# A single-sequence network of sparse attention, state-space, feed-forward, convolution and recurrent layers

A Trainium2 kernel in Tile, and a series of changes to it. Each change is traced through the code, then its result is given.

The kernel carries a residual `x_sb` of 256 tokens by 1024 features through its layers. Weights stream in 1024-column chunks from `wst`, and each chunk is split into a high and a low F32R half, so that `mm3` forms a product from three matmuls. Generators queued on `side` (index, attention, state-space, recurrence) are advanced by `tick` within and between the dense projections and finished by `drain`. The eight PSUM banks are shared out by tag: four `mm`, two `sc`, one `tp` and one `o`. Semaphores between the engines and the reuse of slots follow from the recorded accesses to each tile.

## The inputs

The reference program's inputs, by name, type and shape:

~~~text
x: float32 [1, 256, 1024]
norm1_g: float32 [1, 1024]
w_in: float32 [1, 1024, 11512]
dsa_q_norm: float32 [1, 64]
dsa_k_norm: float32 [1, 64]
nsa_q_norm: float32 [1, 64]
nsa_k_norm: float32 [1, 3, 64]
nsa_cmp_pos: float32 [1, 2, 32, 64]
nsa_cmp_w: float32 [1, 2, 32, 64, 64]
ssd_conv_w: float32 [1, 4, 3072]
ssd_conv_b: float32 [1, 3072]
ssd_dt_bias: float32 [1, 32]
ssd_a_log: float32 [1, 32]
ssd_d: float32 [1, 32]
ssd_norm_g: float32 [1, 2048]
w_br_dsa: float32 [1, 1024, 1024]
w_br_nsa: float32 [1, 1024, 1024]
w_br_ssd: float32 [1, 2048, 1024]
w_out: float32 [1, 1024, 1024]
norm2_g: float32 [1, 1024]
w_ff1: float32 [1, 1024, 4096]
w_ff2: float32 [1, 4096, 1024]
norm_even_2: float32 [1, 1024]
w_in_even_2: float32 [1, 1024, 5120]
conv_a_w_2: float32 [1, 31, 1024]
conv_a_b_2: float32 [1, 1024]
ln_a_g_2: float32 [1, 1024]
ln_a_b_2: float32 [1, 1024]
pool_w_2: float32 [1, 4, 256, 256]
pool_b_2: float32 [1, 4, 256]
pool_scale_2: float32 [1, 1024]
w_out_even_2: float32 [1, 2048, 1024]
norm_odd_2: float32 [1, 1024]
w_in_odd_2: float32 [1, 1024, 3072]
conv_c_w_2: float32 [1, 4, 1536]
conv_c_b_2: float32 [1, 1536]
w_rg_2: float32 [1, 12, 128, 128]
b_rg_2: float32 [1, 1536]
w_ig_2: float32 [1, 12, 128, 128]
b_ig_2: float32 [1, 1536]
lru_lambda_2: float32 [1, 1536]
w_out_odd_2: float32 [1, 1536, 1024]
final_norm_2: float32 [1024]
~~~

## The kernel

This version passes the check below. Parts that the changes do not touch are left out, as marked.

~~~python
from collections import deque
from contextlib import ExitStack
import numpy as np
import concourse.bass as bass
import concourse.tile as tile
from concourse import mybir
import concourse._compat as _compat
def _quiet(msg, *args, **kwargs):
    pass
_compat.warn_once_per_call_stack = _quiet
try:
    bass._b.log.warn_once_per_call_stack = _quiet
except Exception:
    pass
_compat.log.warn_once_per_call_stack = _quiet
F32 = mybir.dt.float32
F32R = mybir.dt.float32r
BF = mybir.dt.bfloat16
I32 = mybir.dt.int32
AF = mybir.ActivationFunctionType
OP = mybir.AluOpType
AX = mybir.AxisListType
P = 128
T = 256
D = 1024
BIG = -1e30
EPS = 1e-6
EPS_LN = 1e-5
_O = {}
# ... lines 30 to 34 left out
def _r(name, a, b):
    return np.arange(_O[name] + a, _O[name] + b)
XTOK = [("dv", 64), ("iw", 8), ("vs", 128), ("vw", 128), ("ng", 48), ("sdt", 32)]
XO = {}
# ... lines 39 to 42 left out
NX = _off
SLOT_HEADS = [j + 8 * s for j in range(8) for s in range(2)]
# ... lines 45 to 57 left out
CH = 1024
def pack_weights(i):
    out = []
    def w_chunk(m, cols):
        out.append(m[:, cols].reshape(8, P, P).transpose(1, 0, 2).reshape(P, CH))
    def x_chunks(m, cols, nk=8):
        n = len(cols)
        for k in range(0, nk, 2):
            b = np.zeros((P, 2, 512), np.float32)
            b[:, :, :n] = m[k * P:(k + 2) * P][:, cols].reshape(2, P, n).transpose(1, 0, 2)
            out.append(b.reshape(P, CH))
    def o_chunks(m):
        for k in range(m.shape[0] // P):
            out.append(m[k * P:(k + 1) * P])
# ... lines 72 to 115 left out
FF_LAG = 3
VEC = {}
def _vec_layout():
    o = 0
    for n, w in (("scw", 96), ("scb", 24), ("sng", 16), ("dk", 1), ("dq", 1), ("nq", 1), ("nk", 3), ("pos", 32),
                 ("caw", 248), ("cab", 8), ("lng", 8), ("lnb", 8), ("pb", 8), ("psc", 8),
                 ("ccw", 48), ("ccb", 12), ("brg", 12), ("big", 12), ("lam", 12)):
        VEC[n] = (o, o + w)
        o += w
    return o
NVEC = _vec_layout()
def pack_vec(i):
    v = np.zeros((P, NVEC), np.float32)
    def put(n, a):
        v[:, VEC[n][0]:VEC[n][1]] = a
    order = list(range(16, 24)) + list(range(16))
    tiles = lambda a: a.reshape(-1, P).T
    cw = i["ssd_conv_w"][0].reshape(4, 24, P)[:, order]
    put("scw", cw.transpose(2, 1, 0).reshape(P, 96))
    put("scb", i["ssd_conv_b"][0].reshape(24, P)[order].T)
    put("sng", tiles(i["ssd_norm_g"][0]))
    for n, a in (("dk", i["dsa_k_norm"][0]), ("dq", i["dsa_q_norm"][0]), ("nq", i["nsa_q_norm"][0])):
        put(n, np.concatenate([a, a])[:, None])
    put("nk", np.concatenate([i["nsa_k_norm"][0]] * 2, axis=1).T)
    put("pos", i["nsa_cmp_pos"][0].reshape(2, 16, 2, 64).transpose(2, 3, 0, 1).reshape(P, 32))
    put("caw", i["conv_a_w_2"][0].reshape(31, 8, P).transpose(2, 1, 0).reshape(P, 248))
    for n, a in (("cab", "conv_a_b_2"), ("lng", "ln_a_g_2"), ("lnb", "ln_a_b_2"), ("pb", "pool_b_2"),
                 ("psc", "pool_scale_2"), ("ccb", "conv_c_b_2"), ("brg", "b_rg_2"), ("big", "b_ig_2"),
                 ("lam", "lru_lambda_2")):
        put(n, tiles(i[a][0]))
    put("ccw", i["conv_c_w_2"][0].reshape(4, 12, P).transpose(2, 1, 0).reshape(P, 48))
    return v
ROWS = ["norm1_g", "norm2_g", "norm_even_2", "norm_odd_2", "final_norm_2"]
def pack_rows(i):
    g = np.stack([i[n].reshape(D) for n in ROWS])
    s = np.stack([i[n].reshape(32) for n in ("ssd_dt_bias", "ssd_a_log", "ssd_d")]).reshape(1, 96)
    return g, s
def pack_small(i):
    cw = i["nsa_cmp_w"][0].reshape(2, 16, P, 64).transpose(0, 2, 1, 3)
    cw = np.concatenate([np.concatenate([cw[0], cw[0]], axis=2).reshape(P, 2048), cw[1].reshape(P, 1024)], axis=1)
    pw = i["pool_w_2"][0].reshape(4, 2, P, 256).transpose(2, 0, 1, 3).reshape(P, 2048)
    rg = i["w_rg_2"][0].transpose(1, 0, 2).reshape(P, 1536)
    ig = i["w_ig_2"][0].transpose(1, 0, 2).reshape(P, 1536)
    return cw, pw, rg, ig
CON = {}
def _con_layout():
    o = 0
    for n, w in (("id", 128), ("tri", 128), ("cm", 128), ("bo", 128), ("bo2", 2),
                 ("va", 32), ("vm", 32), ("rc", 64)):
        CON[n] = (o, o + w)
        o += w
    return o
NCON = _con_layout()
def consts():
    c = np.zeros((P, NCON), np.float32)
    def put(n, a):
        c[:, CON[n][0]:CON[n][1]] = a
    r = np.arange(P)
    put("id", np.eye(P))
    put("tri", r[:, None] <= r[None, :])
    put("cm", np.where(r[None, :] > r[:, None], BIG, 0.0))
    put("bo", (r[:, None] // 64) == (r[None, :] // 64))
    put("bo2", ((r[:, None] // 64) == np.arange(2)[None, :]) / 64.0)
    t = np.arange(2)[None, :, None] * P + r[:, None, None]
    n = np.arange(16)[None, None, :]
    vis = (16 * n + 31 <= t) & (n < 15)
    put("va", np.where(vis, 0.0, BIG).reshape(P, 32))
    put("vm", vis.reshape(P, 32))
    rc = np.stack([1.0 / np.minimum(np.arange(1, 17), w) for w in (2, 4, 8, 16)])
    put("rc", np.broadcast_to(rc.reshape(1, 64), (P, 64)))
    return c
def body(tc, x, wst, vec, gains, rows, con, cmpw, poolw, rgw, igw, out, dbg=None):
    nc = tc.nc
    PE, V, A, G, SY = nc.tensor, nc.vector, nc.scalar, nc.gpsimd, nc.sync
    nch = wst.shape[0]
    with ExitStack() as ctx:
        pool = lambda name, bufs, **k: ctx.enter_context(tc.tile_pool(name=name, bufs=bufs, **k))
        cst = pool("cst", 1)
        wp = pool("wp", 4)
        act = pool("act", 1)
        sm = pool("sm", 2)
        psum = pool("ps", 1, space=bass.MemoryType.PSUM)
        def dump(name, ap):
            if dbg and name in dbg:
                d = dbg[name]
                if ap.dtype == F32R:
                    ap = ap.bitcast(F32)
                SY.dma_start(d, ap)
        WB, RB, LOOK = 4, 4, 2
        raw, spl = {}, {}
        shapes = {}
        st = {"load": 0, "split": 0, "get": 0, "lo": 0}
        def shape_of(c):
            return shapes.get(c, (1, CH))
        def load_to(c):
            while st["load"] <= min(c, nch - 1):
                i = st["load"]
                t = wp.tile([P, CH], F32, name="raw", tag="raw", bufs=RB)
                SY.dma_start(t, wst[i])
                raw[i] = t
                st["load"] += 1
        lo_pool = {"n": 0, "of": 1}
        def split_to(c):
            while st["split"] <= min(c, nch - 1):
                i = st["split"]
                load_to(i)
                h = wp.tile([P, CH], F32R, name="whi", tag="whi", bufs=WB)
                l = wp.tile([P, CH], F32R, name="wlo", tag="wlo", bufs=WB)
                w = raw.pop(i)
                A.activation(h, w, AF.Copy)
                st["lo"] += lo_pool["n"]
                if st["lo"] >= lo_pool["of"]:
# ... lines 228 to 234 left out
        def chunk(nk):
            c = st["get"]
            split_to(c + LOOK)
            st["get"] += 1
            h, l = spl.pop(c)
            v = lambda t: t.rearrange("p (k n) -> p k n", k=nk)
            return v(h), v(l)
        side = deque()
        later = deque()
        def tick(n=1):
            for _ in range(len(later)):
                later.popleft()()
            for _ in range(n):
                while side:
                    try:
                        next(side[0])
                        break
                    except StopIteration:
                        side.popleft()
        def drain(upto=None):
            while later:
                later.popleft()()
            while side and (upto is None or upto in side):
                try:
                    next(side[0])
                except StopIteration:
                    side.popleft()
        rate = {"n": 1}
        con_t = cst.tile([P, NCON], F32, name="con_t")
        vec_t = cst.tile([P, NVEC], F32, name="vec_t")
        row_t = cst.tile([P, 96], F32, name="row_t")
        x_sb = cst.tile([P, 2, D], F32, name="x_sb")
        for m in range(2):
            SY.dma_start(x_sb[:, m], x[m * P:(m + 1) * P])
        A.dma_start(con_t, con)
        def gain(i):
            g = act.tile([P, D], F32, name="gain", tag="gain")
            A.dma_start(g, gains[i:i + 1].to_broadcast([P, D]))
            return g
        g_next = gain(0)
        load_to(2)
        A.dma_start(vec_t, vec)
        A.dma_start(row_t, rows.to_broadcast([P, 96]))
        C = lambda n: con_t[:, CON[n][0]:CON[n][1]]
        ident = C("id")
        tri = C("tri")
        def vv(n, i=0, h=slice(0, P)):
            return vec_t[h, VEC[n][0] + i:VEC[n][0] + i + 1]
        idb = cst.tile([P, P], BF, name="idb")
        cmb = cst.tile([P, P], BF, name="cmb")
        smb = cst.tile([P, P], BF, name="smb")
        trr = cst.tile([P, P], F32R, name="trr")
        ones = cst.tile([P, P], F32, name="ones")
        V.tensor_copy(idb, ident)
        V.tensor_copy(cmb, C("cm"))
        V.tensor_scalar(smb, tri, -1.0, -BIG, op0=OP.add, op1=OP.mult)
        V.tensor_copy(trr, C("tri"))
        G.memset(ones, 1.0)
        def f8(i):
            return act.tile([P, 2048], F32, name=f"f{i}", tag=f"f{i}")
        def f9(i):
            return act.tile([P, 2304], F32, name=f"f{i}", tag=f"f{i}")
        def yt():
            return act.tile([P, 8, T], F32R, name="yT", tag="yT", bufs=4)
        def t2(dt=F32):
            return act.tile([P, 512], dt, name="t2", tag="t2", bufs=6)
        def g4():
            return act.tile([P, D], F32, name="g4", tag="g4", bufs=2)
        nsm = {}
        def s(w, tag, dt=F32, bufs=1):
            return sm.tile([P, w], dt, name=tag, tag=tag, bufs=bufs)
        mm_ps = lambda n=512: psum.tile([P, n], F32, name="mm", tag="mm", bufs=4)
        sc_ps = lambda: psum.tile([P, 512], F32, name="sc", tag="sc", bufs=2)
        tp_ps = lambda: psum.tile([P, 512], F32, name="tp", tag="tp", bufs=1)
        o_ps = lambda: psum.tile([P, 512], F32, name="o", tag="o", bufs=1)
        def rsqrt(xa, w, tag):
            y = s(w, tag + "y")
            a = s(40, "nwa")[:, 0:w]
            h = s(40, "nwh", I32)[:, 0:w]
            V.tensor_scalar(h, xa.bitcast(I32), 1, None, op0=OP.logical_shift_right)
            V.tensor_scalar(y.bitcast(I32), h, -1, 1597463007, op0=OP.mult, op1=OP.add)
            for _ in range(3):
                V.scalar_tensor_tensor(a, y, -0.5, y, op0=OP.mult, op1=OP.mult)
                V.tensor_tensor(a, a, xa, op=OP.mult)
                V.scalar_tensor_tensor(y, a, 1.5, y, op0=OP.add, op1=OP.mult)
            return y
        def split_act(src, hi, lo, scale=None, eng=None):
            if scale is None:
                A.activation(hi, src, AF.Copy)
                (eng or V).tensor_tensor(lo, src, hi.bitcast(F32), op=OP.subtract)
            else:
                A.activation(hi, src, AF.Copy, scale=scale)
                V.scalar_tensor_tensor(lo, src, scale, hi.bitcast(F32), op0=OP.mult, op1=OP.subtract)
        def mm3(ps, ah, al, bh, bl, first, last):
            PE.matmul(ps, lhsT=ah, rhs=bh, start=first, stop=False)
            PE.matmul(ps, lhsT=ah, rhs=bl, start=False, stop=False)
            PE.matmul(ps, lhsT=al, rhs=bh, start=False, stop=last)
        def w_tile(ps, xh, xl, ntick=1):
            wh, wl = chunk(8)
            for k in range(8):
                mm3(ps, wh[:, k], wl[:, k], xh[:, k], xl[:, k], k == 0, k == 7)
                if k == 3:
                    tick(rate["n"])
# ... lines 338 to 350 left out
        def o_chunk(ps, ah, al, first, last):
            wh, wl = chunk(2)
            for m in range(2):
                r = slice(m * P, m * P + P)
                for h in range(2):
                    mm3(ps[2 * m + h], ah[:, r], al[:, r], wh[:, h], wl[:, h], first, last)
        def rms_stats(m, w=D):
            junk = g4()
            ssq = s(1, "ssq")
            A.activation(junk, x_sb[:, m], AF.Square, accum_out=ssq)
            V.tensor_scalar(ssq, ssq, 1.0 / w, EPS, op0=OP.mult, op1=OP.add)
            return rsqrt(ssq, 1, "rn")
        def norm_T(gt, nxt):
            hh = act.tile([P, 8, T], F32R, name="hh", tag="hh")
            hl = act.tile([P, 8, T], F32R, name="hl", tag="hl")
            for m in range(2):
                rs = rms_stats(m)
                for h in range(2):
# ... lines 369 to 375 left out
                    d = (slice(None), slice(4 * h, 4 * h + 4), slice(m * P, m * P + P))
                    split_act(pv, hh[d], hl[d])
            g = gain(nxt)
            return hh, hl, g
        def to_T(src, hi, lo, k0, m, ps=None, eng=None):
            ps = ps if ps is not None else tp_ps()
            for k in range(4):
                PE.transpose(ps[:, k * P:k * P + P], src[:, k * P:k * P + P], ident)
            pv = ps.rearrange("p (k t) -> p k t", k=4)
            d = (slice(None), slice(k0, k0 + 4), slice(m * P, m * P + P))
            split_act(pv, hi[d], lo[d])
        hh, hl, g_next = norm_T(g_next, 1)
        hk = lambda k: hh[:, k]
# ... lines 389 to 393 left out
        ksw = act.tile([P, 512], F32, name="ksw", tag="btok").rearrange("p (i t) -> p i t", i=2)
# ... lines 395 to 399 left out
        def q_evac(ps, dst, key, j):
            A.activation(dst, ps, AF.Copy)
            sq = act.tile([P, T], F32, name="sq", tag="sq", bufs=2)
            A.activation(sq, ps, AF.Square)
            def stats():
                tp = tp_ps()
                for m in range(2):
                    PE.matmul(tp[:, 2 * m:2 * m + 2], lhsT=sq[:, m * P:m * P + P], rhs=C("bo2"),
                              start=True, stop=True)
                V.tensor_scalar(ssq_q[key][:, :, 2 * j:2 * j + 2], tp[:, 0:4].rearrange("p (m s) -> p m s", m=2),
                                EPS, None, op0=OP.add)
            later.append(stats)
        def stat_tile(key, w):
            t = s(2 * w, "ssq_" + key, bufs=1)
            ssq_q[key] = t.rearrange("p (m w) -> p m w", m=2)
            return t
        ssn = stat_tile("n", 20)
        ssd_ = stat_tile("d", 18)
        for i in range(4):
            ps = mm_ps(T)
            w_tile(ps, hh, hl)
            if i < 2:
                A.activation(kv_raw[:, i * T:(i + 1) * T], ps, AF.Copy)
            else:
                q_evac(ps, ksw[:, i - 2], "n", 6 + i)
# ... lines 425 to 445 left out
        for i in range(2):
# ... lines 447 to 449 left out
            for g in range(2):
                V.tensor_tensor(blk[i][:, :, g, 0:15], src[:, :, g],
                                pos[:, :, None].to_broadcast([P, 16, 15]), op=OP.add)
        for j in range(8):
            ps = mm_ps(T)
# ... lines 455 to 457 left out
        xt = act.tile([P, 2, NX], F32, name="xt", tag="xt")
        ps = x_group(hk, lk, 8, NX)
        XS = lambda n, w: slice(XO[n], XO[n] + w)
        for m in range(2):
            A.activation(xt[:, m], ps[m][:, :NX], AF.Copy)
            A.activation(xt[:, m, XS("ng", 48)], ps[m][:, XS("ng", 48)], AF.Sigmoid)
        gate = [xt[:, m, XS("ng", 48)].rearrange("p (b h) -> p b h", b=3) for m in range(2)]
# ... lines 465 to 478 left out
        def attention(qT, rqv, jobs):
            n = len(jobs)
            PT, PB, O = {}, {}, {}
# ... lines 482 to 528 left out
        def causal(ps, m):
            PE.matmul(ps[:, :, m * P:m * P + P], lhsT=idb, rhs=cmb[:, None, :].to_broadcast([P, 2, P]),
                      start=False, stop=True)
        yTn, yTnl = yt(), yt()
        yTd, yTdl = yt(), yt()
        def nsa():
# ... lines 535 to 584 left out
            for m in range(2):
# ... lines 586 to 619 left out
                for g in range(2):
                    o = o_ps()
                    for b in range(2):
                        PE.matmul(o[:, b * 256:b * 256 + 256],
                                  lhsT=pt[:, (2 * g + b) * P:(2 * g + b + 1) * P], rhs=vbd[g],
                                  start=True, stop=True)
                    V.tensor_tensor(y[m].rearrange("p (j g e) -> p j g e", g=2, e=64)[:, :, g],
                                    o.rearrange("p (j e) -> p j e", j=8),
                                    cf[:, 8 * g:8 * g + 8][:, :, None].to_broadcast([P, 8, 64]), op=OP.mult)
                    yield
            dump("ycmp0", y[0])
            dump("ycmp1", y[1])
            jobs = []
            for m in range(2):
                for b, kz, vo in ((1, kzs, "vs"), (2, kzw, "vw")):
                    sums = s(16, "sums", bufs=4)
                    def vf(si, kb, vo=vo):
                        return xt[:, kb, XO[vo] + si * 64:XO[vo] + si * 64 + 64]
                    def done(m, hf, o, b=b, sums=sums):
                        r = slice(8 * hf, 8 * hf + 8)
                        cf = s(8, "cf")
                        V.reciprocal(cf, sums[:, r])
                        V.tensor_tensor(cf, cf, gate[m][:, b, r], op=OP.mult)
                        tmp = t2()
                        V.tensor_tensor(tmp.rearrange("p (h e) -> p h e", h=8),
                                        o.rearrange("p (h e) -> p h e", h=8),
                                        cf[:, :, None].to_broadcast([P, 8, 64]), op=OP.mult)
                        yy = y[m][:, hf * 512:hf * 512 + 512]
                        G.tensor_tensor(yy, yy, tmp, op=OP.add)
                    for j in range(8):
                        jobs.append((m, j, kz, causal, vf, sums, done))
            yield from attention(qn, rqv, jobs)
            dump("yn0", y[0])
            dump("yn1", y[1])
            for m in range(2):
                for hf in range(2):
# ... lines 656 to 659 left out
        dkr = act.tile([P, 512], F32, name="dkr", tag="cbt")[:, 0:T]
        for i in range(4):
# ... lines 662 to 665 left out
            elif i == 1:
                for r in range(4):
                    A.activation(ikz[r * 32:r * 32 + 32, r], ps[r * 32:r * 32 + 32], AF.Copy)
            else:
                A.activation(iqT[:, i - 2], ps, AF.Copy)
            tick(rate["n"])
        def index():
            for m in range(2):
                nk = P * (m + 1)
                ia = idxa[m][:, :nk]
                for i in range(2):
                    for hp in range(2):
                        ps = sc_ps()[:, :2 * nk].rearrange("p (s k) -> p s k", s=2)
                        PE.matmul(ps, lhsT=iqT[:, i, m * P:m * P + P], rhs=ikz[:, 2 * hp:2 * hp + 2, 0:nk],
                                  start=True, stop=True)
                        rl = t2()[:, :2 * nk].rearrange("p (s k) -> p s k", s=2)
                        A.activation(rl, ps, AF.Relu)
# ... lines 683 to 690 left out
                d = ia[:, m * P:m * P + P]
                V.tensor_tensor(d, d, C("cm"), op=OP.add)
                wk = t2()[:, :nk]
                m8 = s(8, "m8")
                src = ia
                for r in range(8):
                    V.max(out=m8, in_=src)
                    V.match_replace(out=wk, in_to_replace=m8, in_values=src, imm_value=-3e38)
                    src = wk
                    if r % 3 == 2:
                        yield
                V.tensor_scalar(wk, wk, -2e38, BIG, op0=OP.is_gt, op1=OP.mult)
                mb = dmask[m]
                if m:
                    V.tensor_copy(mb[:, 0:P], wk[:, 0:P])
                V.tensor_tensor(mb[:, m * P:m * P + P], wk[:, m * P:m * P + P], C("cm"), op=OP.add)
                yield
        dmask = [cst.tile([P, P * (m + 1)], BF, name=f"dmask{m}") for m in range(2)]
        side.append(index())
        def dsa():
            rqd = rsqrt(ssd_, 36, "rd")
            rqv = rqd.rearrange("p (m w) -> p m w", m=2)
            yield
            k_fold(rqv, 16, dkr, kzd, vv("dk"), vv("dq"), False)
            yield
            jobs = []
            y = [g4(), g4()]
            def mask(ps, m):
                nk = P * (m + 1)
                PE.matmul(ps, lhsT=idb, rhs=dmask[m][:, None, :].to_broadcast([P, 2, nk]),
                          start=False, stop=True)
            def vf(si, kb):
                return xt[:, kb, XO["dv"]:XO["dv"] + 64]
            for m in range(2):
                sums = s(16, "sums", bufs=4)
                def done(m, hf, o, sums=sums):
                    r = slice(8 * hf, 8 * hf + 8)
                    cf = s(8, "cf")
                    V.reciprocal(cf, sums[:, r])
                    V.tensor_tensor(y[m][:, hf * 512:hf * 512 + 512].rearrange("p (h e) -> p h e", h=8),
                                    o.rearrange("p (h e) -> p h e", h=8),
                                    cf[:, :, None].to_broadcast([P, 8, 64]), op=OP.mult)
                for j in range(8):
                    jobs.append((m, j, kzd, mask, vf, sums, done))
            yield from attention(qd_t, rqv, jobs)
            dump("yd0", y[0])
            dump("yd1", y[1])
            for m in range(2):
                for hf in range(2):
# ... lines 740 to 752 left out
        def conv4(dst, ps, w, b):
            A.activation(dst, ps, AF.Identity, bias=b, scale=w(3))
            for sh in range(1, 4):
                V.scalar_tensor_tensor(dst[:, sh:], ps[:, :T - sh], w(3 - sh), dst[:, sh:],
                                       op0=OP.mult, op1=OP.add)
        xbc = []
        for j in range(24):
# ... lines 760 to 766 left out
            if j % 8 == 7:
                A.activation(xbc[-1], xbc[-1], AF.Silu)
                dump(f"xbc{j // 8}", xbc[-1])
            tick(rate["n"])
        drain(dsa_g)
# ... lines 772 to 775 left out
        def ssd_small():
            u = s(64, "dtu", bufs=1)
            uv = u.rearrange("p (m h) -> p m h", m=2)
            V.tensor_tensor(uv, xt[:, :, XS("sdt", 32)], row_t[:, None, 0:32].to_broadcast([P, 2, 32]), op=OP.add)
            e = s(64, "dte", bufs=1)
            V.scalar_tensor_tensor(e, u, -1.0, u, op0=OP.mult, op1=OP.max)
            dt_ = softplus(u, e, 64, "dt")
            an = s(32, "an", bufs=1)
            A.activation(an, row_t[:, 32:64], AF.Exp)
            da = s(64, "da", bufs=1)
            V.scalar_tensor_tensor(da.rearrange("p (m h) -> p m h", m=2), dt_.rearrange("p (m h) -> p m h", m=2), -1.0,
                                   an[:, None, :].to_broadcast([P, 2, 32]), op0=OP.mult, op1=OP.mult)
            tp = tp_ps()
            PE.matmul(tp[:, 0:64], lhsT=tri, rhs=da, start=True, stop=True)
            PE.matmul(tp[:, 64:96], lhsT=ones, rhs=da[:, 0:32], start=True, stop=True)
            nac = s(64, "nac", bufs=1)
            V.tensor_scalar(nac, tp[:, 0:64], -1.0, None, op0=OP.mult)
            eac = s(32, "eac", bufs=1)
            A.activation(eac, tp[:, 32:64], AF.Exp)
            dec = s(32, "dec", bufs=1)
            V.tensor_tensor(dec, tp[:, 64:96], nac[:, 0:32], op=OP.add)
            A.activation(dec, dec, AF.Exp)
            dah = s(64, "dah", F32R)
            dal = s(64, "dal", F32R)
            split_act(da, dah, dal)
            return dt_, dah, dal, nac, eac, dec
        def softplus(u, e, w, tag):
            A.activation(e, e, AF.Exp, scale=-1.0)
            r = s(64, "spr", bufs=1)[:, 0:w]
            z = s(64, "spz", bufs=1)[:, 0:w]
            V.tensor_scalar(r, e, 2.0, None, op0=OP.add)
            V.reciprocal(r, r)
            V.tensor_tensor(z, e, r, op=OP.mult)
            V.tensor_tensor(r, z, z, op=OP.mult)
            V.tensor_scalar(e, r, 2.0 / 17, 2.0 / 15, op0=OP.mult, op1=OP.add)
            for q in (13, 11, 9, 7, 5, 3, 1):
                V.tensor_tensor(e, e, r, op=OP.mult)
                V.tensor_scalar(e, e, 2.0 / q, None, op0=OP.add)
            V.tensor_tensor(e, e, z, op=OP.mult)
            V.scalar_tensor_tensor(e, u, 0.0, e, op0=OP.max, op1=OP.add)
            return e
        def ssd():
            dt_, dah, dal, nac, eac, dec = ssd_small()
            dump("dt", dt_)
            yield
            b3 = lambda a: a[:, :, None].to_broadcast([P, 8, 64])
            v3 = lambda a: a.rearrange("p (h e) -> p h e", h=8)
            btok = act.tile([P, 512], F32, name="btok", tag="btok")
            for m in range(2):
                r = slice(m * P, m * P + P)
                sc = sc_ps()
                for g in range(4):
                    PE.matmul(sc[:, g * P:g * P + P], lhsT=bct[:, g, r], rhs=bct[:, 4 + g, r], start=True, stop=True)
                cbt = act.tile([P, 512], F32, name="cbt", tag="cbt")
                A.activation(cbt, sc, AF.Copy)
                if m == 0:
                    tp = tp_ps()
                    for g in range(4):
                        PE.transpose(tp[:, g * P:g * P + P], bct[:, g, r], ident)
                    A.activation(btok, tp, AF.Copy)
                yield
                for g in range(4):
                    hs = slice(m * 32 + g * 8, m * 32 + g * 8 + 8)
                    h8 = slice(g * 8, g * 8 + 8)
                    tp = tp_ps()
                    for k in range(4):
                        PE.transpose(tp[:, k * P:k * P + P], xst[4 * g + k][:, r], ident)
                    xdt = t2()
                    ys = ysd[m][:, g * 512:g * 512 + 512]
                    V.tensor_tensor(v3(xdt), v3(tp), b3(dt_[:, hs]), op=OP.mult)
                    V.tensor_tensor(v3(ys), v3(tp), b3(row_t[:, 64 + g * 8:72 + g * 8]), op=OP.mult)
                    if m == 0:
                        xdd = t2()
                        G.tensor_tensor(v3(xdd), v3(xdt), b3(dec[:, h8]), op=OP.mult)
                    yield
                    ms = []
                    for q in range(2):
                        sc = sc_ps()
                        s4 = sc.rearrange("p (h i) -> p h i", h=4)
                        PE.matmul(s4, lhsT=idb, rhs=smb[:, None, :].to_broadcast([P, 4, P]), start=True, stop=False)
                        for h in range(4):
                            c = m * 32 + g * 8 + q * 4 + h
                            PE.matmul(s4[:, h], lhsT=dah[:, c:c + 1].to_broadcast([P, P]), rhs=trr,
                                      start=False, stop=False)
                            PE.matmul(s4[:, h], lhsT=dal[:, c:c + 1].to_broadcast([P, P]), rhs=trr,
                                      start=False, stop=h == 3)
                        e = t2()
                        ev = e.rearrange("p (h i) -> p h i", h=4)
                        for h in range(4):
                            c = m * 32 + g * 8 + q * 4 + h
                            A.activation(ev[:, h], s4[:, h], AF.Exp, bias=nac[:, c:c + 1])
                        V.tensor_tensor(ev, ev, cbt[:, None, g * P:g * P + P].to_broadcast([P, 4, P]), op=OP.mult)
                        ms.append(ev)
                        yield
                    if m == 0:
                        sc = sc_ps()
                        PE.matmul(sc, lhsT=btok[:, g * P:g * P + P], rhs=xdd, start=True, stop=True)
                        A.activation(hin[:, g], sc, AF.Copy)
                    else:
                        sc = sc_ps()
                        PE.matmul(sc, lhsT=bct[:, 4 + g, r], rhs=hin[:, g], start=True, stop=True)
                        tmp = t2()
                        V.tensor_tensor(v3(tmp), v3(sc), b3(eac[:, h8]), op=OP.mult)
                        G.tensor_tensor(ys, ys, tmp, op=OP.add)
                    yield
                    o = o_ps()
                    for h in range(8):
                        PE.matmul(o[:, h * 64:h * 64 + 64], lhsT=ms[h // 4][:, h % 4], rhs=xdt[:, h * 64:h * 64 + 64],
                                  start=True, stop=True)
                    V.tensor_tensor(ys, ys, o, op=OP.add)
                    yield
# ... lines 887 to 889 left out
        def gates(h):
            ps = x_group(hk, lk, 8, 512)
            g = g4()
            for m in range(2):
                A.activation(g[:, m * 512:m * 512 + 512], ps[m], AF.Sigmoid)
            tick(rate["n"])
            return g
# ... lines 897 to 911 left out
        drain(ssd_g)
        dump("ys0", ysd[0])
        dump("ys1", ysd[1])
        dump("mix1", mix)
        ssy = s(8, "ssy", bufs=1)
        syh = [yt(), yt()]
        syl = [yt(), yt()]
        def z_side(g):
            for m in range(2):
                for k in range(0, 4, 2):
                    tp = tp_ps()
                    for kk in range(2):
                        c = (4 * g + k + kk) * P
                        PE.transpose(tp[:, kk * P:kk * P + P], ysd[m][:, c:c + P], ident)
                    for kk in range(2):
                        f = 4 * g + k + kk
                        d = (slice(None), f % 8, slice(m * P, m * P + P))
                        split_act(tp[:, kk * P:kk * P + P], syh[f // 8][d], syl[f // 8][d], scale=vv("sng", f))
                    yield
        for g in range(4):
# ... lines 932 to 944 left out
        drain()
        dump("syh0", syh[0])
        dump("syh1", syh[1])
        mh = act.tile([P, 8, T], F32R, name="hh", tag="hh")
        ml = act.tile([P, 8, T], F32R, name="hl", tag="hl")
        def mix_T(h):
            for m in range(2):
                to_T(mix[:, m, h * 512:h * 512 + 512], mh, ml, 4 * h, m)
                yield
# ... lines 954 to 963 left out
        for h in range(2):
            ps = x_group(lambda k: mh[:, k], lambda k: ml[:, k], 8, 512)
            for m in range(2):
                d = x_sb[:, m, h * 512:h * 512 + 512]
                V.tensor_tensor(d, d, ps[m], op=OP.add)
        dump("x1", x_sb)
        hh, hl, g_next = norm_T(g_next, 2)
        acc = [mm_ps() for _ in range(4)]
        fr = {}
        for t in range(32 + FF_LAG):
            if t < 32:
# ... lines 975 to 978 left out
                r = act.tile([P, T], F32, name="sq", tag="sq", bufs=2)
# ... lines 980 to 990 left out
        def add_out(acc):
            for m in range(2):
                for h in range(2):
                    d = x_sb[:, m, h * 512:h * 512 + 512]
                    V.tensor_tensor(d, d, acc[2 * m + h], op=OP.add)
        add_out(acc)
        dump("x2", x_sb)
        lo_pool["n"], lo_pool["of"] = 1, 1
        hh, hl, g_next = norm_T(g_next, 3)
        PW = 30 + T
# ... lines 1001 to 1010 left out
        def conv31(k):
            u = up[:, k]
            d = cva[:, k]
            A.activation(d, u[:, 30:30 + T], AF.Identity, bias=vv("cab", k), scale=vv("caw", k * 31 + 30))
            for tap in range(30):
                V.scalar_tensor_tensor(d, u[:, tap:tap + T], vv("caw", k * 31 + tap), d, op0=OP.mult, op1=OP.add)
                if tap % 3 == 2:
                    yield
            if k == 0:
                mean_ps["o"] = o_ps()
            PE.matmul(mean_ps["o"][:, 0:T], lhsT=ones, rhs=d, start=k == 0, stop=k == 7)
        def ln():
            mu = act.tile([P, T], F32, name="sq", tag="sq", bufs=2)
            A.activation(mu, mean_ps["o"][:, 0:T], AF.Copy, scale=1.0 / D)
            vps = o_ps()
            for k in range(8):
# ... lines 1027 to 1031 left out
            rs = act.tile([P, T], F32, name="sq", tag="sq", bufs=2)
# ... lines 1033 to 1035 left out
            for k in range(8):
# ... lines 1037 to 1039 left out
                V.tensor_tensor(d, d, ag[:, k], op=OP.mult)
                split_act(d, eh[0][:, k], el[0][:, k])
                yield
        av = {}
        rate["n"] = 2
        for t in range(8):
# ... lines 1046 to 1050 left out
            sg = act.tile([P, T], F32, name="sq", tag="sq", bufs=2)
# ... lines 1052 to 1055 left out
        def pools():
            for g, n in enumerate((1, 2, 3, 4)):
# ... lines 1058 to 1073 left out
                hv = hd.rearrange("p (k t) -> p k t", k=2)
                V.tensor_tensor(hv, cur[:, :, 16:32], rc[:, None, :].to_broadcast([P, 2, 16]), op=OP.mult)
                V.tensor_tensor(hv, hv, d[:, :, 0:16], op=OP.subtract)
                V.scalar_tensor_tensor(d[:, :, 16:], cur[:, :, 32:], 1.0 / w, d[:, :, 16:], op0=OP.mult, op1=OP.subtract)
                V.tensor_copy(d[:, :, 0:16], hv)
                yield
        for t in range(8):
            ps = mm_ps(T)
            w_tile(ps, hh, hl)
            A.activation(bv[:, t, 16:], ps, AF.Copy)
            tick(rate["n"])
        pools_g = pools()
# ... lines 1086 to 1099 left out
        for e in range(8):
# ... lines 1101 to 1106 left out
            V.scalar_tensor_tensor(d, ps, vv("pb", e), d, op0=OP.add, op1=OP.mult)
            split_act(d, eh[1][:, e], el[1][:, e], scale=vv("psc", e))
        drain()
        side.append(ln())
# ... lines 1111 to 1117 left out
        add_out(acc)
        dump("x3", x_sb)
        rate["n"] = 1
        lo_pool["n"], lo_pool["of"] = 1, 4
        hh, hl, g_next = norm_T(g_next, 4)
        xc = [f8(0), f8(1)]
        sg_ = [f8(2), f8(3)]
        rgt = f9(4)[:, 0:1536]
        igt = f9(5)[:, 0:1536]
        A.dma_start(rgt, rgw)
        A.dma_start(igt, igw)
        at = lambda a, k: a[k // 8][:, (k % 8) * T:(k % 8 + 1) * T]
        lam = vec_t[:, VEC["lam"][0]:VEC["lam"][1]]
        nl = s(12, "nl", bufs=1)
# ... lines 1132 to 1140 left out
        def lru(k0):
            R, I, Aa = g4(), g4(), f8(6)
            v = lambda a, i: a[:, i * T:(i + 1) * T]
            for i in range(4):
                k = k0 + i
                sc = sc_ps()
                PE.matmul(sc[:, 0:T], lhsT=rgt[:, k * P:k * P + P], rhs=at(xc, k), start=True, stop=True)
                PE.matmul(sc[:, T:2 * T], lhsT=igt[:, k * P:k * P + P], rhs=at(xc, k), start=True, stop=True)
                A.activation(v(R, i), sc[:, 0:T], AF.Sigmoid, bias=vv("brg", k))
                A.activation(v(I, i), sc[:, T:2 * T], AF.Sigmoid, bias=vv("big", k))
                yield
            th = Aa[:, 1024:2048]
            a = Aa[:, 0:1024]
            for i in range(4):
                A.activation(v(th, i), v(R, i), AF.Tanh, scale=c8[:, 12 + k0 + i:13 + k0 + i])
            for i in range(4):
                A.activation(v(a, i), v(R, i), AF.Exp, scale=c8[:, k0 + i:k0 + i + 1])
                V.tensor_tensor(v(I, i), v(I, i), at(xc, k0 + i), op=OP.mult)
            yield
            V.tensor_scalar(R, th, 1.0, None, op0=OP.add)
            V.reciprocal(R, R)
            V.tensor_tensor(th, th, R, op=OP.mult)
            yield
            A.activation(th, th, AF.Sqrt, scale=2.0)
            V.tensor_tensor(I, I, th, op=OP.mult)
            yield
            for i in range(4):
                V.tensor_tensor_scan(at(xc, k0 + i), v(a, i), v(I, i), 0.0, op0=OP.mult, op1=OP.add)
            yield
        def fin(k0):
            for i in range(4):
                k = k0 + i
                d = at(sg_, k)
                V.tensor_tensor(d, d, at(xc, k), op=OP.mult)
                split_act(d, oh[k // 8][:, k % 8], ol[k // 8][:, k % 8])
                yield
        for k in range(12):
            ps = mm_ps(T)
            w_tile(ps, hh, hl)
            conv4(at(xc, k), ps, lambda t: vv("ccw", k * 4 + t), vv("ccb", k))
            tick()
            if k % 4 == 3:
                side.append(lru(k - 3))
                if k == 3:
                    pass
        for k in range(12):
            ps = mm_ps(T)
            w_tile(ps, hh, hl)
            A.activation(at(sg_, k), ps, AF.Silu)
            tick()
            if k % 4 == 3:
                pass
        drain()
        for k0 in (0, 4, 8):
            side.append(fin(k0))
        acc = [mm_ps() for _ in range(4)]
        drain()
        for k in range(12):
            o_chunk(acc, oh[k // 8][:, k % 8], ol[k // 8][:, k % 8], k == 0, k == 11)
        add_out(acc)
        dump("x4", x_sb)
        for m in range(2):
            rs = rms_stats(m)
# ... lines 1204 to 1206 left out
def host_arrays(inputs):
    i = {k: np.asarray(v) for k, v in inputs.items()}
    g, srow = pack_rows(i)
    cw, pw, rg, ig = pack_small(i)
    a = dict(x=i["x"].reshape(T, D), wst=pack_weights(i), vec=pack_vec(i), gains=g, rows=srow, con=consts(),
             cmpw=cw, poolw=pw, rgw=rg, igw=ig)
    return {k: np.ascontiguousarray(v) for k, v in a.items()}
def kernel(**inputs):
    import concourse.bacc as _bacc
    from concourse.bass_utils import run_bass_kernel_spmd as _run
    arr = host_arrays(inputs)
    nc = _bacc.Bacc("TRN2", target_bir_lowering=False, num_devices=1)
    feeds, args = {}, {}
    for n, a in arr.items():
        feeds["in_" + n] = a
        args[n] = nc.dram_tensor("in_" + n, a.shape, mybir.dt.from_np(a.dtype), kind="ExternalInput").ap()
    args["out"] = nc.dram_tensor("out_0", (T, D), F32, kind="ExternalOutput").ap()
# ... lines 1224 to 1228 left out
~~~

## The check

Each version is built for the chip and then run in the instruction-level simulator with its race detector on. The run must end, and the outputs must be finite and agree with the reference within bounds. A version can fail by a data race (a PSUM bank conflict among them), a semaphore race, a deadlock, NaN or inf, wrong values, a read of memory that it has not written, or a refusal by the build. The simulator fills memory that was never written with NaN and refuses most reads of bytes that still belong to an earlier tile. Tile gives a tile its slot at its first write; tiles of one tag take their slots in the order in which the code first writes them, while other ready work may be reordered; a deadlock over slots is found when the kernel is built.

## Change 1, to the kernel above

~~~diff
--- before.py
+++ after.py
@@ -160,7 +160,7 @@
 CON = {}
 def _con_layout():
     o = 0
-    for n, w in (("id", 128), ("tri", 128), ("cm", 128), ("bo", 128), ("bo2", 2),
+    for n, w in (("id", 128), ("tri", 128), ("cm", 128), ("sm", 128), ("bo", 128), ("bo2", 2),
                  ("va", 32), ("vm", 32), ("rc", 64)):
         CON[n] = (o, o + w)
         o += w
@@ -174,6 +174,7 @@
     put("id", np.eye(P))
     put("tri", r[:, None] <= r[None, :])
     put("cm", np.where(r[None, :] > r[:, None], BIG, 0.0))
+    put("sm", np.where(r[:, None] > r[None, :], BIG, 0.0))
     put("bo", (r[:, None] // 64) == (r[None, :] // 64))
     put("bo2", ((r[:, None] // 64) == np.arange(2)[None, :]) / 64.0)
     t = np.arange(2)[None, :, None] * P + r[:, None, None]
@@ -195,6 +196,7 @@
         act = pool("act", 1)
         sm = pool("sm", 2)
         psum = pool("ps", 1, space=bass.MemoryType.PSUM)
+        pass
         def dump(name, ap):
             if dbg and name in dbg:
                 d = dbg[name]
@@ -283,12 +285,10 @@
         idb = cst.tile([P, P], BF, name="idb")
         cmb = cst.tile([P, P], BF, name="cmb")
         smb = cst.tile([P, P], BF, name="smb")
-        trr = cst.tile([P, P], F32R, name="trr")
         ones = cst.tile([P, P], F32, name="ones")
         V.tensor_copy(idb, ident)
         V.tensor_copy(cmb, C("cm"))
-        V.tensor_scalar(smb, tri, -1.0, -BIG, op0=OP.add, op1=OP.mult)
-        V.tensor_copy(trr, C("tri"))
+        V.tensor_copy(smb, C("sm"))
         G.memset(ones, 1.0)
         def f8(i):
             return act.tile([P, 2048], F32, name=f"f{i}", tag=f"f{i}")
@@ -795,10 +795,7 @@
             dec = s(32, "dec", bufs=1)
             V.tensor_tensor(dec, tp[:, 64:96], nac[:, 0:32], op=OP.add)
             A.activation(dec, dec, AF.Exp)
-            dah = s(64, "dah", F32R)
-            dal = s(64, "dal", F32R)
-            split_act(da, dah, dal)
-            return dt_, dah, dal, nac, eac, dec
+            return dt_, da, nac, eac, dec
         def softplus(u, e, w, tag):
             A.activation(e, e, AF.Exp, scale=-1.0)
             r = s(64, "spr", bufs=1)[:, 0:w]
@@ -815,7 +812,7 @@
             V.scalar_tensor_tensor(e, u, 0.0, e, op0=OP.max, op1=OP.add)
             return e
         def ssd():
-            dt_, dah, dal, nac, eac, dec = ssd_small()
+            dt_, da, nac, eac, dec = ssd_small()
             dump("dt", dt_)
             yield
             b3 = lambda a: a[:, :, None].to_broadcast([P, 8, 64])
@@ -855,9 +852,7 @@
                         PE.matmul(s4, lhsT=idb, rhs=smb[:, None, :].to_broadcast([P, 4, P]), start=True, stop=False)
                         for h in range(4):
                             c = m * 32 + g * 8 + q * 4 + h
-                            PE.matmul(s4[:, h], lhsT=dah[:, c:c + 1].to_broadcast([P, P]), rhs=trr,
-                                      start=False, stop=False)
-                            PE.matmul(s4[:, h], lhsT=dal[:, c:c + 1].to_broadcast([P, P]), rhs=trr,
+                            PE.matmul(s4[:, h], lhsT=da[:, c:c + 1].to_broadcast([P, P]), rhs=tri,
                                       start=False, stop=h == 3)
                         e = t2()
                         ev = e.rearrange("p (h i) -> p h i", h=4)
~~~

The change adds a host-built `"sm"` plane to `con`, copies it into `smb`, and replaces the two F32R matmuls per head over `dah`, `dal` and `trr` with one F32 matmul over `da` and `tri`. Two things are to be checked: whether `smb` holds the same causal mask as before, and whether each `s4` accumulation still opens and closes correctly with `da` intact until its last read.

`smb` was computed as (`tri` - 1) times 1e30. `tri` is 1 where the row is at most the column, so this gave 0 there and -1e30 elsewhere. The new plane is `np.where(r[:, None] > r[None, :], BIG, 0.0)`, which puts the same two values on the same pairs before the cast to BF. `put` and `C` both look up `CON`, and `con_t` is sized by `NCON`, so the 128 added columns shift host and device alike.

Each group is now five matmuls. The mask matmul has `start=True` and writes all 512 fp32 columns, one bank. The Trainium skill's page "PSUM — Partial Sum Buffer" says that a later matmul without that flag adds where the written bit is set. The four head matmuls do so on 128 columns each, and `stop=h == 3` closes the group.

The broadcast column of `da` against `tri` gives the sum of `da` over rows up to the column, the quantity that `dah` plus `dal` carried. `da` is returned in place of the pair, and its slot is released only after all its accesses.

Verdict: it passes the check.

Result: the version passed the check.

## Change 2, on top of change 1

This one passes the check and is taken as given; some later changes start from it.

~~~diff
--- before.py
+++ after.py
@@ -196,7 +196,7 @@
         act = pool("act", 1)
         sm = pool("sm", 2)
         psum = pool("ps", 1, space=bass.MemoryType.PSUM)
-        pass
+        ctx.enter_context(tc.manual_schedule())
         def dump(name, ap):
             if dbg and name in dbg:
                 d = dbg[name]
~~~

## Change 3, on top of change 2

~~~diff
--- before.py
+++ after.py
@@ -174,7 +174,6 @@
     put("id", np.eye(P))
     put("tri", r[:, None] <= r[None, :])
     put("cm", np.where(r[None, :] > r[:, None], BIG, 0.0))
-    put("sm", np.where(r[:, None] > r[None, :], BIG, 0.0))
     put("bo", (r[:, None] // 64) == (r[None, :] // 64))
     put("bo2", ((r[:, None] // 64) == np.arange(2)[None, :]) / 64.0)
     t = np.arange(2)[None, :, None] * P + r[:, None, None]
~~~

The change deletes the `put("sm", ...)` line in `consts`, while `_con_layout` keeps the `"sm"` columns and `smb` is still copied from `C("sm")`. Two things are to be checked: whether `smb` holds `BIG` wherever the row exceeds the column, and whether the entries of `ev` above the causal limit are finite and zero before the matmuls into `o` read them.

`consts` starts from `c = np.zeros((P, NCON), np.float32)`, and `_con_layout` still reserves 128 columns named `"sm"`. Without the `put` they stay zero. `con` is loaded whole into `con_t`, so `V.tensor_copy(smb, C("sm"))` reads written memory and makes `smb` zero everywhere. No pair holds `BIG`.

`s4[p, i]` is then only the sum of `da` over rows up to i, and `nac` at row p is minus the sum up to p. `da` is minus `dt_` times an exponential, so it is never positive. For p above i the exponent is therefore the sum of |`da`| over rows i + 1 to p, up to 127 terms. An fp32 exponential overflows above about 88.7, which a mean of 0.7 per token reaches at row 127, column 0.

In a head that decays this fast, `A.activation(ev[:, h], s4[:, h], AF.Exp, bias=nac[:, c:c + 1])` writes inf below the diagonal. This happens before the multiply by `cbt` and the matmuls into `o`. Non-causal entries that stay finite are at least 1, not zero.

Verdict: it produces NaN or inf.

Result: the version produced NaN or inf.

~~~text
NonfiniteError: dt.float32@sc_3447_set+256:[[512, 128], [1, 128]]_acted has 109 nonfinite elements, 0.665283203125%
~~~

## Change 4, to the kernel above

~~~diff
--- before.py
+++ after.py
@@ -827,7 +827,8 @@
                 for g in range(4):
                     PE.matmul(sc[:, g * P:g * P + P], lhsT=bct[:, g, r], rhs=bct[:, 4 + g, r], start=True, stop=True)
                 cbt = act.tile([P, 512], F32, name="cbt", tag="cbt")
-                A.activation(cbt, sc, AF.Copy)
+                V.tensor_tensor(cbt.rearrange("p (g i) -> p g i", g=4), sc.rearrange("p (g i) -> p g i", g=4),
+                                tri[:, None, :].to_broadcast([P, 4, P]), op=OP.mult)
                 if m == 0:
                     tp = tp_ps()
                     for g in range(4):
~~~

The change evacuates the scores in `sc` to `cbt` with a Vector multiply by `tri`, broadcast over the four groups, in place of the Scalar copy. Two things are to be checked: whether `tri` keeps exactly the row and column pairs of `cbt` that the `smb` mask keeps in `ev`, and whether the multiply's PSUM and SBUF operands and its write to `cbt` are legal and ordered.

`tri` is 1 where row p is at most column i and 0 elsewhere, while `smb` holds -1e30 exactly where p exceeds i. In `cbt` the row is the token of `lhsT=bct[:, g, r]` and the column that of `rhs=bct[:, 4 + g, r]`. `ev[:, h]` is multiplied by `cbt[:, None, g * P:g * P + P]`, so it has the same axes. On kept pairs the stored value is the score times 1.0, which is exact. On the other pairs `ev` is 0 after the Exp, so its product with 0 is 0.

`sc` is one bank of 512 fp32 columns, seen as four groups of 128, each written by its own matmul. `tri` comes from `con_t` in SBUF with step 0 over the groups. The Trainium skill's PSUM page allows a VectorE instruction one tensor input from PSUM, and this one has one. Both inputs start at partition 0, and the output is fp32 in SBUF.

The multiply waits for all four matmuls. `cbt` has one slot, and at m = 1 its first write waits for the m = 0 multiplies of `ev`, which are written earlier.

Verdict: it passes the check.

Result: the version passed the check.

## Change 5, on top of change 2

~~~diff
--- before.py
+++ after.py
@@ -1160,9 +1160,13 @@
             V.tensor_tensor(I, I, th, op=OP.mult)
             yield
             for i in range(4):
-                V.tensor_tensor_scan(at(xc, k0 + i), v(a, i), v(I, i), 0.0, op0=OP.mult, op1=OP.add)
-            yield
+                V.tensor_tensor_scan(v(R, i), v(a, i), v(I, i), 0.0, op0=OP.mult, op1=OP.add)
+            dump(f"hs{k0}", R)
+            hs[k0] = R
+            yield
+        hs = {}
         def fin(k0):
+            R = hs[k0]
             for i in range(4):
                 k = k0 + i
                 d = at(sg_, k)
~~~

The change makes `tensor_tensor_scan` in `lru` write to `R` instead of `at(xc, k0 + i)`, records `R` in `hs`, and has `fin` fetch it. Two things are to be checked: whether the operand that `fin` multiplies into `at(sg_, k)` holds the scan's result, and whether each `R`, a `g4` tile with `bufs=2`, keeps its slot through its last read.

`conv4(at(xc, k), ps, ...)` writes the convolution into `xc`. `lru` now only reads it, as `rhs` of the two gate matmuls and in the multiply into `v(I, i)`. The scan was the line that replaced those columns by the recurrence, and it now writes `v(R, i)`. `fin` binds `R = hs[k0]`, but its product is still `V.tensor_tensor(d, d, at(xc, k), op=OP.mult)`. For all 12 values of k, `at(sg_, k)` is multiplied by the convolution output, and no multiply reads the scan's result.

Six `g4` tiles, an `R` and an `I` from each of three `lru` calls, share two slots. `tick` and `drain` advance only `side[0]`, so one `lru` is written to its end before the next begins. The last access to `R` is the scan's write, because `hs` holds only a Python name. The slots hold, and nothing is refused.

The wrong product passes through `oh` and `ol` into 12 `o_chunk` calls, and `add_out(acc)` adds it to `x_sb`, which the last `rms_stats` reads. The recurrence is missing from the output, so its values are wrong.

Verdict: it gives wrong values.

Result: the version gave wrong values.

~~~text
output 0 (1, 256, 1024): relative error 1.161e+00 (under 2e-2 is asked for); farthest at (0, 181, 717): -98.08483123779297 for 45.988006591796875
~~~

## Change 6, to the kernel above

~~~diff
--- before.py
+++ after.py
@@ -852,7 +852,6 @@
                     for q in range(2):
                         sc = sc_ps()
                         s4 = sc.rearrange("p (h i) -> p h i", h=4)
-                        PE.matmul(s4, lhsT=idb, rhs=smb[:, None, :].to_broadcast([P, 4, P]), start=True, stop=False)
                         for h in range(4):
                             c = m * 32 + g * 8 + q * 4 + h
                             PE.matmul(s4[:, h], lhsT=dah[:, c:c + 1].to_broadcast([P, P]), rhs=trr,
~~~

The change removes the matmul of `idb` with `smb` that preceded the `dah` and `dal` matmuls in each `s4` group. Two things are to be checked: whether the first remaining matmul into each part of `s4` overwrites what the `sc` bank held before, and whether the non-causal entries of `ev` are zero when the matmuls into `o` read them.

The group is now eight matmuls, a `dah` and a `dal` one for each of four heads, and each has `start=False`. `sc_ps` hands out one bank of 512 fp32 columns from two slots, and `index` alone has passed eight `sc` tiles through them before `ssd` runs. At m = 0, g = 0, q = 0, h = 0 the `dah` matmul is the first access to its new tile.

The Trainium skill's PSUM page states that a matmul without the start flag adds where the written bit is set and overwrites where it is clear, and that only TensorE instructions change those bits, which a matmul sets on the columns it writes. This accumulation therefore reads bytes that still belong to an earlier `sc` tile, and the simulator refuses that. On the chip, the bits left by the earlier tile would decide whether its stale data enters the sum.

The lost mask is a second fault. For row p above column i the exponent becomes the sum of |`da`| over rows i + 1 to p, so `ev` is at least 1 where zero is needed. The Exp reads `s4` only after these matmuls, so the accumulation is met first.

Verdict: it reads memory that it has not written, or goes out of bounds.

Result: the version read memory that it had not written, or went out of bounds.

~~~text
RuntimeError: Attempt to read data for psum tensor sc_3451 (id: 219) accessed memory that's potentially conflicting with
  - sc_3261 (line 307, 
~~~

## Change 7, to the kernel above

~~~diff
--- before.py
+++ after.py
@@ -864,7 +864,8 @@
                         for h in range(4):
                             c = m * 32 + g * 8 + q * 4 + h
                             A.activation(ev[:, h], s4[:, h], AF.Exp, bias=nac[:, c:c + 1])
-                        V.tensor_tensor(ev, ev, cbt[:, None, g * P:g * P + P].to_broadcast([P, 4, P]), op=OP.mult)
+                        V.scalar_tensor_tensor(ev, ev, 3e38, cbt[:, None, g * P:g * P + P].to_broadcast([P, 4, P]),
+                                               op0=OP.min, op1=OP.mult)
                         ms.append(ev)
                         yield
                     if m == 0:
~~~

The change replaces the multiply of `ev` by `cbt` with a `scalar_tensor_tensor` that first takes the minimum of `ev` and 3e38. Two things are to be checked: whether the minimum leaves every causal value of `ev` unchanged and the masked ones at zero, and whether the in-place instruction accepts the broadcast `cbt` operand with the same element pairing as before.

`da` is minus `dt_` times `an`, a softplus times an exponential, so it is never positive. For row p at most column i, `s4` plus `nac` is the sum of `da` over rows p + 1 to i, and `ev` is at most 1 up to rounding. For p above i the `smb` matmul has added -1e30, which swamps the sum, and the Exp gives 0. The immediate 3e38 lies below the fp32 limit of about 3.4e38 and far above 1, so the minimum returns its input on every entry.

The instruction forms (`ev` min 3e38) times `cbt`. The operand `cbt[:, None, g * P:g * P + P]`, stretched to [P, 4, P], has step 0 over h and step 1 over i, so `ev[p, h, i]` meets `cbt[p, g * 128 + i]`. Both inputs lie in SBUF and start at partition 0. The output covers exactly the elements of the first input, each written from its own value.

The four Exp writes are accesses to the tile `e`. The instruction waits for them, and the matmuls into `o` wait for it.

Verdict: it passes the check.

Result: the version passed the check.

## Change 8, on top of change 1

~~~diff
--- before.py
+++ after.py
@@ -174,7 +174,6 @@
     put("id", np.eye(P))
     put("tri", r[:, None] <= r[None, :])
     put("cm", np.where(r[None, :] > r[:, None], BIG, 0.0))
-    put("sm", np.where(r[:, None] > r[None, :], BIG, 0.0))
     put("bo", (r[:, None] // 64) == (r[None, :] // 64))
     put("bo2", ((r[:, None] // 64) == np.arange(2)[None, :]) / 64.0)
     t = np.arange(2)[None, :, None] * P + r[:, None, None]
@@ -285,6 +284,7 @@
         idb = cst.tile([P, P], BF, name="idb")
         cmb = cst.tile([P, P], BF, name="cmb")
         smb = cst.tile([P, P], BF, name="smb")
+        trr = cst.tile([P, P], F32R, name="trr")
         ones = cst.tile([P, P], F32, name="ones")
         V.tensor_copy(idb, ident)
         V.tensor_copy(cmb, C("cm"))
~~~

The change deletes the `put("sm", ...)` line in `consts` and declares the tile `trr` again, with `smb` still copied from `C("sm")`. Two things are to be checked: whether `trr` needs no write because nothing reads it, and whether `smb` holds `BIG` wherever the row exceeds the column when the `s4` matmul adds it.

The version it starts from has no name `trr`, and its head matmuls take `rhs=tri`. This diff adds only the `cst.tile` call, so no instruction writes the tile or reads it. A tile takes its slot at its first write, so `trr` never takes one and exposes no unwritten bytes. That place is harmless.

`smb` is a copy of `C("sm")`. In `consts` the array begins as `np.zeros((P, NCON), np.float32)`, and the only line that filled those 128 columns is gone. `smb` is zero on every pair, and its matmul with `idb` opens the group with zeros.

With `da` never positive, `s4[p, i]` plus `nac` for row p above column i is the sum of |`da`| over rows i + 1 to p. Over up to 127 rows a mean of 0.7 carries it past 88.7, where an fp32 exponential overflows. The first instruction to meet such a sum is `A.activation(ev[:, h], s4[:, h], AF.Exp, bias=nac[:, c:c + 1])`. It writes inf into the non-causal corner of that head, ahead of the multiply by `cbt`.

Verdict: it produces NaN or inf.

Result: the version produced NaN or inf.

~~~text
NonfiniteError: dt.float32@sc_3446_set+256:[[512, 128], [1, 128]]_acted has 109 nonfinite elements, 0.665283203125%
~~~

## Change 9, on top of change 1

~~~diff
--- before.py
+++ after.py
@@ -174,7 +174,6 @@
     put("id", np.eye(P))
     put("tri", r[:, None] <= r[None, :])
     put("cm", np.where(r[None, :] > r[:, None], BIG, 0.0))
-    put("sm", np.where(r[:, None] > r[None, :], BIG, 0.0))
     put("bo", (r[:, None] // 64) == (r[None, :] // 64))
     put("bo2", ((r[:, None] // 64) == np.arange(2)[None, :]) / 64.0)
     t = np.arange(2)[None, :, None] * P + r[:, None, None]
~~~

The change deletes the line of `consts` that fills the `"sm"` columns, leaving the layout entry and the copy of `C("sm")` into `smb` in place. Two things are to be checked: whether the exponentials in `ev` stay finite and vanish for non-causal pairs, and whether the `"sm"` columns of `con` supply the mask that `smb` adds to `s4`.

`ev[:, h]` is Exp of `s4[:, h]` with bias `nac[:, c:c + 1]`. The head matmul of `da` with `tri` puts into `s4[p, i]` the sum of `da` over rows up to i, and `nac` at row p is minus the sum up to p. Since `da` is never positive, the exponent is at most 0 up to rounding for p up to i. For p above i it equals the sum of |`da`| over rows i + 1 to p. These entries vanish only if the mask term drives the exponent far below zero.

That term is `smb`, copied from the `"sm"` columns. `_con_layout` still allots them, and `consts` builds its array with `np.zeros`, so they arrive as zeros in `con_t`, written but empty. The matmul of `idb` with `smb` opens the group with 0 in all 512 columns.

The largest exponent, at row 127 and column 0, has 127 positive terms. A mean of 0.7 passes 88.7, above which an fp32 exponential is inf. The Exp writes that inf into `ev` in a fast-decaying head, and finiteness is lost there, before `cbt` or `o` is involved.

Verdict: it produces NaN or inf.

Result: the version produced NaN or inf.

~~~text
NonfiniteError: dt.float32@sc_3445_set+256:[[512, 128], [1, 128]]_acted has 109 nonfinite elements, 0.665283203125%
~~~
